# A change to a kernel

A Trainium2 kernel in Tile. Each change is traced through the code before it is run; then its result is given, and at the end why.

## The inputs

From the reference program:

~~~python
D_MODEL = 1024
BATCH = 1
SEQ = 1024
DEPTH = 1
HEAD_DIM = 64
N_HEADS = D_MODEL // HEAD_DIM
NSA_HEADS = N_HEADS // 2
SB_HEADS = N_HEADS - NSA_HEADS
NSA_KV_GROUPS = 2
NSA_REP = NSA_HEADS // NSA_KV_GROUPS
CMP_BLOCK = 32
CMP_STRIDE = 16
CMP_HIDDEN = 256
SEL_BLOCK = 64
SEL_TOP = 8
SEL_QBLK = 32
WINDOW = 512
QBLK = 128
N_BUCKETS = 32
MAX_DISTANCE = 128
D_FF = 2816
CONV_WIDTH = 3
EPS = 1e-6
NEG_INF = -1e30
FORCED_BONUS = 1e6
NSA_WIDTH = NSA_HEADS * HEAD_DIM
SB_WIDTH = SB_HEADS * HEAD_DIM
KV_WIDTH = NSA_KV_GROUPS * HEAD_DIM
GATE_WIDTH = NSA_HEADS * 3
IN_SPLIT_SIZES = (NSA_WIDTH, KV_WIDTH, KV_WIDTH, KV_WIDTH, KV_WIDTH, KV_WIDTH, KV_WIDTH,
                  GATE_WIDTH, SB_WIDTH, SB_WIDTH, SB_WIDTH)
IN_COLS = sum(IN_SPLIT_SIZES)
kernel_name = 'hybrid_nsa_stickbreaking_convffn'
_drawn_inputs = setup_inputs
def setup_inputs(seed: int = 0) -> dict:
    key = jax.random.key(seed)
    ks = jax.random.split(key, 24)
    f32 = jnp.float32
    L = DEPTH
    def normal(k, shape, scale):
        return jax.random.normal(k, shape, f32) * scale
    def gain(k, shape):
        return 1.0 + 0.02 * jax.random.normal(k, shape, f32)
    return {
        'x': normal(ks[0], (BATCH, SEQ, D_MODEL), 1.0),
        'norm1_w': gain(ks[1], (L, D_MODEL)),
        'w_in': normal(ks[2], (L, D_MODEL, IN_COLS), D_MODEL ** -0.5),
        'cmp_pos_k': normal(ks[3], (L, CMP_BLOCK, HEAD_DIM), 0.1),
        'cmp_pos_v': normal(ks[4], (L, CMP_BLOCK, HEAD_DIM), 0.1),
        'cmp_k_w1': normal(ks[5], (L, CMP_BLOCK * HEAD_DIM, CMP_HIDDEN), (CMP_BLOCK * HEAD_DIM) ** -0.5),
        'cmp_k_w2': normal(ks[6], (L, CMP_HIDDEN, HEAD_DIM), CMP_HIDDEN ** -0.5),
        'cmp_v_w1': normal(ks[7], (L, CMP_BLOCK * HEAD_DIM, CMP_HIDDEN), (CMP_BLOCK * HEAD_DIM) ** -0.5),
        'cmp_v_w2': normal(ks[8], (L, CMP_HIDDEN, HEAD_DIM), CMP_HIDDEN ** -0.5),
        'gate_b': normal(ks[9], (L, GATE_WIDTH), 0.01),
        'nsa_out_norm_w': gain(ks[10], (L, NSA_WIDTH)),
        'sb_out_norm_w': gain(ks[11], (L, SB_WIDTH)),
        'w_out': normal(ks[12], (L, D_MODEL, D_MODEL), D_MODEL ** -0.5),
        'norm2_w': gain(ks[13], (L, D_MODEL)),
        'w_up': normal(ks[14], (L, D_MODEL, 2 * D_FF), D_MODEL ** -0.5),
        'conv_w': normal(ks[15], (L, CONV_WIDTH, 2 * D_FF), CONV_WIDTH ** -0.5),
        'conv_b': normal(ks[16], (L, 2 * D_FF), 0.01),
        'w_down': normal(ks[17], (L, D_FF, D_MODEL), D_FF ** -0.5),
        'rel_bias': normal(ks[18], (N_BUCKETS, NSA_HEADS), 0.1),
        'final_norm_w': gain(ks[19], (D_MODEL,)),
    }
def setup_inputs(seed=0):
    import zlib
    import numpy as np
    out = dict(_drawn_inputs(seed))
    spreads = {}
    factors = {'cmp_pos_k': 3.007,
     'gate_b': 8.0,
     'nsa_out_norm_w': 5.094,
     'sb_out_norm_w': 5.092,
     'norm2_w': 4.769,
     'conv_b': 8.0,
     'final_norm_w': 2.848}
    for name, (base, spread) in spreads.items():
        noise = np.random.default_rng([zlib.crc32(name.encode()), seed]).standard_normal(out[name].shape)
        drawn = base * np.exp(spread * noise) if base else spread * noise
        out[name] = jnp.asarray(drawn.astype(out[name].dtype))
    for name, factor in factors.items():
        out[name] = (out[name] * factor).astype(out[name].dtype)
    return out
~~~

## The kernel

This version passes the check below. Parts that the changes do not touch are left out, as marked.

~~~python
import math
from contextlib import ExitStack
import numpy as np
import concourse.bass as bass
import concourse.tile as tile
from concourse import mybir
from concourse.masks import make_identity
F32 = mybir.dt.float32
F32R = mybir.dt.float32r
BF16 = mybir.dt.bfloat16
I32 = mybir.dt.int32
AF = mybir.ActivationFunctionType
ALU = mybir.AluOpType
AX = mybir.AxisListType
PSUM = bass.MemoryType.PSUM
DRAM = bass.MemoryType.DRAM
P = 128
T = 1024
DM = 1024
KT = DM // P
NB = T // P
HD = 64
G = 2
R = 4
NBKT = 32
MAXD = 128
NCMP = 63
FF = 2816
NF = FF // P
EPS = 1e-6
NEG = -1e30
# ... lines 32 to 38 stand in the diff
    nf = np.maximum(n, 1).astype(np.float32)
    lb = half + (np.log(nf / np.float32(half)) / np.float32(math.log(MAXD / half))
                 * np.float32(NBKT - half)).astype(np.int32)
    lb = np.minimum(lb, NBKT - 1)
# ... lines 43 to 53 stand in the diff
    def __init__(self, tc, a, ctx):
        self.tc, self.nc, self.a, self.ctx = tc, tc.nc, a, ctx
        self.n = 0
        self.turn = {}
        self.alias = {}
        self.pp = ctx.enter_context(tc.tile_pool(name="pp", bufs=2, space=PSUM))
        self.small = ctx.enter_context(tc.tile_pool(name="small", bufs=2))
        self.const = ctx.enter_context(tc.tile_pool(name="const", bufs=1))
        self.dram = ctx.enter_context(tc.tile_pool(name="dram", bufs=1, space=DRAM))
# ... lines 63 to 65 left out
    def pool(self, name, side="left"):
        return self.tc.tile_pool(name=name, bufs=1, side=side, reuse_waits="tile")
    BUFS = {"mm": 2, "z": 3, "tr": 2, "o": 1}
    def ps(self, tag):
        cyc = self.alias.get(tag)
        if cyc:
            self.turn[tag] = (self.turn.get(tag, -1) + 1) % len(cyc)
            tag = cyc[self.turn[tag]]
        return self.pp.tile([P, 512], F32, tag=tag, name=self.uid("ps_" + tag), bufs=self.BUFS[tag])
    def tl(self, pool, shape, tag, bufs=1, dt=F32):
        return pool.tile(shape, dt, tag=tag, name=self.uid(tag), bufs=bufs)
    def st(self, shape, tag, bufs=2, dt=F32):
        return self.tl(self.small, shape, tag, bufs, dt)
    def constants(self):
        nc, a, const = self.nc, self.a, self.const
        self.ident = const.tile([P, P], F32, name="ident")
        make_identity(nc, self.ident)
        self.identb = const.tile([P, P], BF16, name="identb")
        nc.vector.tensor_copy(self.identb, self.ident)
        self.ii = const.tile([P, HD], F32, name="ii")
        nc.vector.tensor_add(self.ii, self.ident[:, 0:HD], self.ident[:, HD:P])
        self.zero = const.tile([P, 1], F32, name="zero")
        nc.vector.memset(self.zero, 0.0)
        mk = const.tile([P, P], F32, name="sbmask_f")
        nc.vector.memset(mk, 0.0)
        nc.gpsimd.affine_select(mk, mk, pattern=[[-1, P]], compare_op=ALU.is_gt, fill=NEG, base=0,
                                channel_multiplier=1)
        self.sbmask = const.tile([P, P], BF16, name="sbmask")
# ... lines 94 to 118 stand in the diff
        y = self.st([P, 16], "ry", 4)[:, :n]
        t = self.st([P, 16], "rt", 4)[:, :n]
        nc.vector.tensor_scalar(v, ss, scale, EPS, op0=ALU.mult, op1=ALU.add)
        nc.vector.tensor_scalar(y.bitcast(I32), v.bitcast(I32), -0.5, 1597463007.0, op0=ALU.mult, op1=ALU.add)
        for _ in range(3):
            nc.vector.scalar_tensor_tensor(t, y, -0.5, v, op0=ALU.mult, op1=ALU.mult)
            nc.vector.tensor_mul(t, t, y)
            nc.vector.scalar_tensor_tensor(y, t, 1.5, y, op0=ALU.add, op1=ALU.mult)
        return y
    def evac_hl(self, hi, lo, src, scale=None):
        nc = self.nc
        if scale is None:
            nc.scalar.activation(hi, src, AF.Copy)
            nc.vector.tensor_sub(lo, src, f(hi))
        else:
            nc.scalar.activation(hi, src, AF.Copy, scale=scale)
            nc.vector.scalar_tensor_tensor(lo, src, scale, f(hi), op0=ALU.mult, op1=ALU.subtract)
    def split_w(self, raw, hi, lo):
        nc = self.nc
        nc.scalar.activation(hi, raw, AF.Copy)
        nc.gpsimd.tensor_sub(lo, raw, f(hi))
    def load_cols(self, pool, src, c0, bufs=2, rbufs=2, parts=1):
        out = []
        n = KT // parts
        for i in range(parts):
            raw = self.tl(pool, [P, n, P], "wr", rbufs)
            hi = self.tl(pool, [P, n, P], "wh", bufs, F32R)
            lo = self.tl(pool, [P, n, P], "wl", bufs, F32R)
            self.nc.sync.dma_start(raw, src.rearrange("(k p) c -> p k c", p=P)[:, i * n:(i + 1) * n, c0:c0 + P])
            self.split_w(raw, hi, lo)
            out += [(hi[:, k, :], lo[:, k, :]) for k in range(n)]
        return out
    def mm3(self, out, pairs, fill=None):
        for _ in self.mm3_steps(out, pairs):
            if fill is not None:
                next(fill, None)
    def mm3_steps(self, out, pairs):
        nc = self.nc
        last = len(pairs) - 1
        for i, (lh, ll, rh, rl) in enumerate(pairs):
            nc.tensor.matmul(out, lh, rh, start=(i == 0), stop=False)
            nc.tensor.matmul(out, lh, rl, start=False, stop=False)
            nc.tensor.matmul(out, ll, rh, start=False, stop=(i == last))
            yield
    def transpose_in(self, blocks, hi, lo, scales):
        for _ in self.transpose_steps(blocks, hi, lo, scales):
            pass
    def transpose_steps(self, blocks, hi, lo, scales):
        nc = self.nc
        for k in range(KT):
            pt = self.ps("tr")
            for j in range(4):
                nc.tensor.transpose(pt[:, j * P:(j + 1) * P], blocks[j][k], self.ident)
            self.evac_hl(hi(k), lo(k), pt.rearrange("p (j t) -> p j t", j=4), scales[:, k:k + 1])
            yield
    def proj_t(self, w, uh, ul, evac):
        for c in range(2):
            pm = self.ps("mm")
            s = slice(c * 512, c * 512 + 512)
            self.mm3(pm, [(w[k][0], w[k][1], uh[:, k, s], ul[:, k, s]) for k in range(KT)])
            evac(c, pm)
    def evac_q(self, places, pm):
        nc = self.nc
        for e in range(2):
            own, oth = slice(64 * e, 64 * e + 64), slice(64 - 64 * e, 128 - 64 * e)
            q = places[e]
            src = pm[own, :]
            if len(q.shape) == 3:
                src = src.rearrange("p (j t) -> p j t", j=q.shape[1])
            nc.scalar.activation(q[own], src, AF.Copy, scale=0.125)
            nc.vector.scalar_tensor_tensor(q[oth], src, 0.125, f(q[own]), op0=ALU.mult, op1=ALU.subtract)
    def evac_k(self, ka, kb, c, pm):
        nc = self.nc
        s = slice(c * 512, c * 512 + 512)
        for e in range(2):
            own, oth = slice(64 * e, 64 * e + 64), slice(64 - 64 * e, 128 - 64 * e)
            nc.scalar.activation(ka[e][own, s], pm[own, :], AF.Copy)
            nc.scalar.activation(ka[e][oth, s], pm[own, :], AF.Copy)
            nc.vector.tensor_sub(kb[e][own, s], pm[own, :], f(ka[e][own, s]))
            nc.vector.tensor_sub(kb[e][oth, s], pm[own, :], f(ka[e][own, s]))
    def head_norm(self, sq, o, out):
        for _ in self.head_norm_steps(sq, o, out):
            pass
    def head_norm_steps(self, sq, o, out):
        nc = self.nc
        n, m = o.shape[1], o.shape[2]
        nc.gpsimd.tensor_mul(sq, o, o)
        yield
        yield
        ss = self.st([P, 16], "hss", 2)
        nc.vector.tensor_reduce(ss[:, :n * m].rearrange("p (a b) -> p a b", a=n), sq, axis=AX.X, op=ALU.add)
        r = self.rstd(ss[:, :n * m], n * m, 1.0 / HD)
# ... lines 211 to 220 stand in the diff
                yield from self.mm3_steps(pm, [w[k] + (uh[:, k, s], ul[:, k, s]) for k in range(KT)])
                evac(c, pm)
# ... lines 223 to 231 stand in the diff
        for c in range(2):
            pt = self.ps("tr")
            for j in range(4):
                kb = 4 * c + j
                nc.tensor.transpose(pt[:, j * P:(j + 1) * P], vt[:, kb * P:(kb + 1) * P], self.ident)
            src = pt.rearrange("p (j h d) -> p j h d", j=4, h=2)
            for e in range(2):
                v = V[e][:, 4 * c:4 * c + 4, :]
                self.evac_hl(v[:, :, 0:HD], v[:, :, HD:P], src[:, :, e, :])
        ops += [V, ka, kb_, qs]
        yield
    def sb_attend(self, p, ops, work, mx):
        osb = self.tl(work, [P, NB, 2, HD], "osb")
        units = []
        for e in range(2):
            for m in range(NB // 2):
                nk = 2 * m + 2
                u = {"e": e, "m": m, "carry": [None, None], "o": None}
                bs = list(range(nk, 0, -4))
                for b1 in bs:
                    units.append((u, max(0, b1 - 4), b1, b1 == bs[0], b1 == bs[-1]))
        aux = []
        for i in range(len(units) + self.SB_LAG):
            gens = []
            if i < len(units):
                gens.append(self.sb_front(ops, work, units[i]))
            if i >= self.SB_LAG:
                gens.append(self.sb_back(ops, work, units[i - self.SB_LAG], osb, mx, p, aux))
            while gens:
                for gen in list(gens):
                    if next(gen, self) is self:
                        gens.remove(gen)
# ... lines 264 to 267 left out
        for gen in aux:
            yield from gen
    SB_LAG = 2
    def sb_front(self, ops, work, chunk):
        nc = self.nc
        u, b0, b1, _, _ = chunk
        V, ka, kb_, qs = ops
        e, m, carry = u["e"], u["m"], u["carry"]
        A = u[b1] = self.tl(work, [P, 2, 512], "A", 4)
        for j in range(2):
            qb = 2 * m + j
            be = min(b1, qb + 1)
            w = (be - b0) * P
            n = max(w, 256)
            lq = qs[e][:, qb * P:(qb + 1) * P]
            tt = self.tl(work, [P, 513], "tt", 4)
            z = self.ps("z")
            ks = slice(b0 * P, b0 * P + n)
            diag = be == qb + 1
            nc.tensor.matmul(z[:, :n], lq, ka[e][:, ks], start=True, stop=False)
            nc.tensor.matmul(z[:, :n], lq, kb_[e][:, ks], start=False, stop=not diag)
# ... lines 289 to 292 left out
            if carry[j] is None:
# ... lines 294 to 297 left out
            nc.vector.tensor_tensor_scan(rev, rev, rev, 1.0 if carry[j] is None else carry[j],
                                         op0=ALU.mult, op1=ALU.bypass)
            carry[j] = tt[:, 0:1]
            nc.gpsimd.tensor_mul(A[:, j, 0:w], A[:, j, 0:w], tt[:, 1:w + 1])
            if be < b1:
                nc.gpsimd.memset(A[:, j, w:w + P], 0.0)
            yield
    def sb_back(self, ops, work, chunk, osb, mx, p, aux):
        nc = self.nc
        u, b0, b1, first, last = chunk
        e, m = u["e"], u["m"]
        V = ops[0][e]
# ... lines 310 to 315 stand in the diff
                for j in range(2):
                    c0 = (k0 + kk - b0) * P
                    nc.tensor.transpose(pt[:, kk * 256 + j * P:kk * 256 + (j + 1) * P], A[:, j, c0:c0 + P], self.ident)
# ... lines 319 to 331 stand in the diff
        ot = self.tl(work, [P, 256], "ot", 2)
        self.nc.scalar.activation(ot, o[:, :256], AF.Copy)
        yield
        self.finish(ot, osb[:, 2 * m:2 * m + 2, e, :])
        yield
        if m == NB // 2 - 1:
            sq = self.tl(work, [P, 513], "tt", 4)[:, 0:512].rearrange("p (b h d) -> p b h d", h=1, d=HD)
            yield from self.head_norm_steps(
                sq, osb[:, :, e:e + 1, :],
                mx[:, :, p * P + HD * e:p * P + HD * e + HD].rearrange("p b (h d) -> p b h d", h=1))
    def finish(self, ot, out):
        nc = self.nc
        pt = self.ps("tr")
# ... lines 345 to 386 stand in the diff
        kvc = pool.tile([P, 2, G, HD], F32, name="kvc")
        nc.sync.dma_start(kvc, self.kvc_d)
        self.kca, self.kcb = (pool.tile([P, G, 256], F32R, name=n) for n in ("kca", "kcb"))
        self.vca = pool.tile([P, G, P], F32R, name="vca")
        nc.vector.memset(f(self.kca), 0.0)
        nc.vector.memset(f(self.kcb), 0.0)
        self.evac_hl(self.kca[:, :, 0:HD], self.kcb[:, :, 0:HD], kvc[:, 0])
        self.evac_hl(self.vca[:, :, 0:HD], self.vca[:, :, HD:P], kvc[:, 1])
        self.bnear = pool.tile([P, 8, 256], F32, name="bnear")
        nc.sync.dma_start(self.bnear, self.bnear_d)
        self.bcmp = pool.tile([P, 8, 120], F32, name="bcmp")
        nc.sync.dma_start(self.bcmp, self.bcmp_d)
        self.mwin = pool.tile([P, 384], F32, name="mwin")
        nc.vector.memset(self.mwin, 0.0)
        nc.gpsimd.affine_select(self.mwin[:, :P], self.mwin[:, :P], pattern=[[1, P]], compare_op=ALU.is_gt,
                                fill=NEG, base=0, channel_multiplier=-1)
        self.score = pool.tile([P, 4, 16], F32, name="score")
        nc.vector.memset(self.score, 0.0)
        for i in range(4):
            for hf in range(2):
                cur = 2 * (i + 4) + hf
                rows = slice(64 * hf, 64 * hf + 64)
                nc.vector.memset(self.score[rows, i, 0:1], 1e6)
                nc.vector.memset(self.score[rows, i, cur - 1:cur + 1], 1e6)
                if cur < 15:
                    nc.vector.memset(self.score[rows, i, cur + 1:16], NEG)
    def compress(self, cp, wp, uh, ul):
        nc, a = self.nc, self.a
        kvc = self.tl(cp, [P, 2, G, HD], "kvc")
        nc.vector.memset(kvc, 0.0)
        for kv, c0 in enumerate((C_KC, C_VC)):
            src = self.tl(cp, [P, T], "kct")
            w = self.load_cols(wp, a["w_in"], c0, bufs=3, rbufs=2, parts=2)
# ... lines 420 to 426 stand in the diff
            pos = self.tl(cp, [32, 2, HD], "pos")
            for i in range(2):
                nc.sync.dma_start(pos[:, i, :], a[f"cmp_pos_{name}"])
            w2 = self.tl(cp, [P, 2, 2, HD], "w2")
            for i in range(2):
                nc.sync.dma_start(w2[:, :, i, :], a[f"cmp_{name}_w2"].rearrange("(t p) d -> p t d", p=P))
            pt = self.ps("tr")
            nc.tensor.transpose(pt[:, :32], pos.rearrange("p i d -> p (i d)"), self.ident[:32, :32])
            post = self.tl(cp, [P, 32], "post")
            nc.vector.tensor_copy(post, pt[:, :32])
            w1 = a[f"cmp_{name}_w1"].rearrange("(a p) h -> p a h", p=P)
            ph = self.ps("mm")
            for hb in range(2):
                blk = self.tl(cp, [P, 8, G, NCMP], "blk", 2)
                for g in range(G):
                    rows = slice(64 * g, 64 * g + 64)
                    sv = src[rows, :]
                    for par in range(2):
                        off = 16 * hb + par
                        x = bass.AP(tensor=sv.tensor, offset=sv.offset + off, ap=[sv.ap[0], [2, 8], [16, NCMP]])
                        pv = post[rows, off:16 * hb + 16:2][:, :, None].to_broadcast([64, 8, NCMP])
                        nc.vector.tensor_add(blk[64 * par:64 * par + 64, :, g, :], x, pv)
                for i in range(8):
                    if i % 2 == 0:
                        w1t = self.tl(cp, [P, 2, 256], "w1", 3)
# ... lines 452 to 457 stand in the diff
            pt = self.ps("tr")
            for t in range(2):
                nc.tensor.transpose(pt[:, 126 * t:126 * t + 126], hid[:, t * P:(t + 1) * P], self.ident[:126, :126])
            ht = self.tl(cp, [P, 2, G, P], "ht")
            nc.gpsimd.memset(ht, 0.0)
            sv = pt[:, :252].rearrange("p (t g n) -> p t g n", t=2, g=G)
            for i in range(2):
                nc.vector.tensor_copy(ht[:, :, :, 64 * i:64 * i + NCMP], sv)
            pk = self.ps("mm")
# ... lines 467 to 481 left out
    def logits(self, work, g, hp, qb, kA, kB, first, masks, near, tag, width, res):
        nc = self.nc
        L = (qb + 1 - first) * P
        nlo = max(qb - 1, 0) * P
        far = nlo - first * P
# ... lines 487 to 494 left out
        for i in range(2):
# ... lines 496 to 499 left out
            for (p0, p1) in pieces:
                n = max(p1 - p0, 256)
                k0 = first * P + p0
                z = self.ps("z")
                nc.tensor.matmul(z[:, :n], lq, kA[:, k0:k0 + n], start=True, stop=False)
                nc.tensor.matmul(z[:, :n], lq, kB[:, k0:k0 + n], start=False, stop=True)
                self.ttr(lg[i][:, p0:p1], z[:, :p1 - p0], masks(k0, k0 + p1 - p0), prev, mx[:, i, slot:slot + 1])
# ... lines 507 to 509 left out
            if i == 0:
                zn = self.ps("z")
# ... lines 512 to 523 left out
    def softmax(self, lg, mx, L, gate):
        nc = self.nc
        s = self.st([P, 2], "s", 4)
        for i in range(2):
            nc.scalar.activation(lg[i][:, :L], lg[i][:, :L], AF.Exp, scale=-1.0, bias=mx[:, i, 3:4],
                                 accum_out=s[:, i:i + 1])
            yield
        r = self.st([P, 2], "r", 4)
        nc.vector.reciprocal(r, s)
        for i in range(2):
            nc.gpsimd.tensor_scalar(lg[i][:, :L], lg[i][:, :L], r[:, i:i + 1], gate[:, i:i + 1],
                                    op0=ALU.mult, op1=ALU.mult)
            yield
# ... lines 537 to 542 stand in the diff
            for i in range(n):
                for h in range(2):
                    nc.tensor.transpose(pt[:, i * 256 + h * P:i * 256 + (h + 1) * P],
                                        lg[h][:, (i0 + i) * P:(i0 + i + 1) * P], self.ident)
# ... lines 547 to 558 stand in the diff
        lc = self.tl(work, [P, R, HD], "lc", 2)
        for h2 in range(2):
            z = self.ps("z")
            for i in range(2):
                lq = self.qn[:, qb, g * R + 2 * h2 + i, :]
                zo = z[:, i * 256:(i + 1) * 256]
# ... lines 565 to 567 left out
            nc.vector.tensor_add(lc[:, 2 * h2:2 * h2 + 2, :],
                                 z.rearrange("p (i n) -> p i n", i=2)[:, :, 0:HD],
                                 self.bcmp[:, hh:hh + 2, 56 - 8 * qb:120 - 8 * qb])
            yield
        nm = self.st([P, R], "nmc", 2)
        nc.vector.tensor_reduce(nm, lc, axis=AX.X, op=ALU.max, negate=True)
        s = self.st([P, R], "sc", 2)
        for h in range(R):
            nc.scalar.activation(lc[:, h, :], lc[:, h, :], AF.Exp, bias=nm[:, h:h + 1], accum_out=s[:, h:h + 1])
        if qb == 0:
            nc.gpsimd.affine_select(lc, lc, pattern=[[0, R], [-16, HD]], compare_op=ALU.is_ge, fill=0.0,
                                    base=-31, channel_multiplier=1)
        r = self.st([P, R], "rc", 2)
# ... lines 581 to 584 left out
        if qb >= 4:
            isum = self.st([P, 65], "isum", 2)
            nc.vector.memset(isum[:, 0:1], 0.0)
            nc.vector.tensor_reduce(isum[:, 1:65], lc.rearrange("p h n -> p n h"), axis=AX.X, op=ALU.add)
            imp = self.st([P, 16], "imp", 2)
# ... lines 590 to 617 left out
        pt = self.ps("tr")
        for h in range(R):
            nc.tensor.transpose(pt[:, h * P:(h + 1) * P], f(pc[:, h, :]), self.ident)
        ph = self.tl(work, [P, 512], "pch", 2, F32R)
# ... lines 622 to 624 left out
    def sparse(self, work, mxs):
# ... lines 626 to 628 left out
        cmp_of, rows, acc = {}, {}, {}
        aux = []
        on = {}
        def drain(gen):
            for _ in gen:
                pass
        def front(job):
# ... lines 636 to 638 left out
            if br == "win":
                first = max(qb - 4, 0)
# ... lines 641 to 648 left out
        def middle(job):
            lg, mx, L, gate, _ = rows[job]
            yield from self.softmax(lg, mx, L, gate)
        def back(job):
            qb, g, hp, br = job
            lg, _, L, _, first = rows.pop(job)
            if br == "win":
                o = acc[(qb, g, hp)] = self.ps("o")
                ph = cmp_of[(qb, g)][3]
# ... lines 658 to 663 left out
        def rest(qb, g, hp, o):
# ... lines 665 to 672 left out
            if g == 1 and hp == 1:
                nrm = self.tl(self.nt, [P, 512], "nb", 2).rearrange("p (o h d) -> p o h d", o=1, d=HD)
# ... lines 675 to 710 left out
        for gen in aux:
# ... lines 712 to 718 left out
        for k0 in self.KORDER[::2]:
# ... lines 720 to 739 left out
    def out_first(self, work, mxs):
# ... lines 741 to 752 left out
        for tb in range(3):
# ... lines 754 to 756 left out
        for i, k in enumerate(self.KORDER):
            for tb in range(3):
                if i == 0:
                    pms[tb] = self.ps("z")
                self.out_product(pms[tb], w, tb, [k])
                yield
            next(load, None)
# ... lines 764 to 766 left out
        for tb in range(3):
            nc.vector.tensor_add(mxs[:, tb, :], pms[tb], mxs[:, tb, :])
        for tb in range(3, NB):
            pm = self.ps("z")
            for k in self.KORDER:
                self.out_product(pm, w, tb, [k])
                yield
            nc.vector.tensor_add(mxs[:, tb, :], pm, mxs[:, tb, :])
    MID, LAG = 1, 3
    def row_transpose(self, rows, out):
        nc = self.nc
        pt = self.ps("tr")
        for k in range(4):
            nc.tensor.transpose(pt[:, k * P:(k + 1) * P], rows[:, k * P:(k + 1) * P], self.ident)
        src = pt.rearrange("p (k t) -> p k t", k=4)
        self.evac_hl(out[:, 0:4, :], out[:, 4:8, :], src)
    def run(self):
        nc, a, tc, ctx = self.nc, self.a, self.tc, self.ctx
        self.constants()
        hr = ctx.enter_context(self.pool("hright", "right"))
        mxs = hr.tile([P, NB, 512], F32, name="mxs")
        st_u = ExitStack()
        up = st_u.enter_context(self.pool("up"))
        uh = up.tile([P, KT, T], F32R, name="uh")
# ... lines 791 to 819 stand in the diff
                        fill = self.sb_project(p + 1, wp, stk[1 - p % 2], vp, uh, ul, nxt)
                    else:
# ... lines 822 to 829 stand in the diff
            st_a.close()
            st_b.close()
        nq = ctx.enter_context(self.pool("nq", "right"))
        self.qn = nq.tile([P, NB, 8, P], F32R, name="qn")
        self.nt = ctx.enter_context(self.pool("nt", "right"))
        self.mts = nq.tile([P, NB, 8, P], F32R, name="mts")
# ... lines 836 to 838 left out
        nsap = st_attn.enter_context(self.pool("nsap", "right"))
        self.vs = nsap.tile([P, NB, G, P], F32R, name="vs")
        self.vw = nsap.tile([P, NB, G, P], F32R, name="vw")
        self.gates = nsap.tile([P, NB, 24], F32, name="gates")
        w_in = a["w_in"]
        with self.pool("wv") as wv:
            for src, ka, kb in ((C_KW, self.kwa, self.kwb), (C_KS, self.ksa, self.ksb)):
                self.proj_t(self.load_cols(wp, w_in, src, bufs=3, parts=2), uh, ul,
                            lambda c, pm, ka=ka, kb=kb: self.evac_k(ka, kb, c, pm))
            self.project_v(wv, uh, ul)
            for p in range(4):
                self.proj_t(self.load_cols(wp, w_in, C_QN + p * P, bufs=3, parts=2), uh, ul,
                            lambda c, pm, p=p: self.evac_q(
                                [self.qn[:, 4 * c:4 * c + 4, 2 * p + e, :] for e in range(2)], pm))
        st_u.close()
        self.alias = {"tr": ["tr", "tr", "mm"], "o": ["o", "mm"]}
        with self.pool("tabs") as tabs, self.pool("nw") as work, self.pool("lgs") as self.lgs:
            self.load_tables(tabs)
# ... lines 857 to 862 stand in the diff
        for i, sv in enumerate(src):
            nc.scalar.activation(junk, sv, AF.Square, accum_out=ss[:, i:i + 1])
        if len(src) == 2:
            nc.vector.tensor_add(ss[:, 0:1], ss[:, 0:1], ss[:, 1:2])
        return ss[:, 0:1]
    def normalise(self, src, dst):
        nc = self.nc
        r = self.rstd(self.square_sums(dst[0], src), 1, 1.0 / DM)
        for sv, dv in zip(src, dst):
            nc.vector.tensor_scalar(dv, sv, r[:, 0:1], None, op0=ALU.mult)
    def project_v(self, pool, uh, ul):
        nc, a = self.nc, self.a
        n = 2 * P + 24
        src = a["w_in"].rearrange("(k p) c -> p k c", p=P)
        hi, lo = [], []
        for i in range(2):
            h_ = pool.tile([P, 4, n], F32R, tag="wh", name=self.uid("wh"), bufs=2)
            l_ = pool.tile([P, 4, n], F32R, tag="wl", name=self.uid("wl"), bufs=2)
            for j in range(4):
# ... lines 882 to 886 left out
                hi.append(h_[:, j, :])
                lo.append(l_[:, j, :])
        gb = pool.tile([P, 24], F32, name="gb", bufs=1)
        nc.sync.dma_start(gb, a["gate_b"].rearrange("(o c) -> o c", o=1).to_broadcast([P, 24]))
        for tb in range(NB):
            pm = self.ps("mm")
            s = slice(tb * P, (tb + 1) * P)
            self.mm3(pm[:, :n], [(uh[:, k, s], ul[:, k, s], hi[k], lo[k]) for k in range(KT)])
# ... lines 895 to 899 left out
    def mlp(self, mxs):
# ... lines 901 to 907 left out
        blocks = []
# ... lines 909 to 915 left out
        fill = None
        with self.pool("wo") as wo:
# ... lines 918 to 924 left out
            for tb in range(NB):
                pm = self.ps("mm")
# ... lines 927 to 932 left out
                if tb == 3:
                    fill = self.transpose_steps(blocks, lambda k: half(k, 0, 0), lambda k: half(k, 0, 1), self.w_norm2)
                    blocks = []
# ... lines 936 to 940 left out
    def ffn(self, h, half, ffw, between):
        nc, a, tc = self.nc, self.a, self.tc
        with self.pool("ff") as ff, ExitStack() as st_fd:
# ... lines 944 to 947 left out
            rows = []
            def up(i):
# ... lines 950 to 956 left out
                for gv, c in order:
                    fill = None
                    if i == 0:
                        if (gv, c) == (1, 0):
                            fill = between
# ... lines 962 to 967 left out
                    pm = self.ps("mm")
# ... lines 969 to 998 left out
            def down(fs, tbs, last=False):
                for tb in tbs:
# ... lines 1001 to 1007 left out
                    if last:
                        y = self.tl(ffw, [P, KT, P], "wr", 2).rearrange("p k c -> p (k c)")
                        ss = self.square_sums(self.tl(self.nt, [P, 512], "na", 2), [h[i][:, tb, :] for i in range(2)])
# ... lines 1011 to 1013 left out
            def finish(tb, y, ss):
                r = self.rstd(ss, 1, 1.0 / DM)
                for i in range(2):
# ... lines 1017 to 1020 left out
                    else:
                        nc.vector.scalar_tensor_tensor(y[:, cs], h[i][:, tb, :], r[:, 0:1], fnw[:, cs],
                                                       op0=ALU.mult, op1=ALU.mult)
                nc.sync.dma_start(a["out"][tb * P:(tb + 1) * P, :], y)
            early, late = range(NB // 2), range(NB // 2, NB)
# ... lines 1026 to 1038 left out
            down(range(NF - 4, NF), range(6, NB), True)
            finish(*rows.pop(0))
_INS = ["x", "norm1_w", "w_in", "cmp_pos_k", "cmp_pos_v", "cmp_k_w1", "cmp_k_w2", "cmp_v_w1", "cmp_v_w2",
        "gate_b", "nsa_out_norm_w", "sb_out_norm_w", "w_out", "norm2_w", "w_up", "conv_w", "conv_b",
# ... lines 1043 to 1046 left out
        Kern(tc, aps, ctx).run()
def kernel(**inputs):
    import concourse.bacc as bacc
    from concourse.bass_utils import run_bass_kernel_spmd
    nc = bacc.Bacc("TRN2", target_bir_lowering=False, num_devices=1)
    arrays, aps = {}, {}
# ... lines 1053 to 1060 stand in the diff
    with tile.TileContext(nc) as tc:
        emit(tc, aps)
    r = run_bass_kernel_spmd(nc, [arrays], core_ids=[0])
    return r.results[0]["out_d"].reshape(1, T, DM)
~~~

## The check

Each version is built for the chip and then run in the instruction-level simulator with its race detector on. The run must end, and the outputs must be finite and agree with the reference within bounds. A version can fail by a data race, a semaphore race, a deadlock, NaN or inf, wrong values, a read of memory that it has not written, or a refusal by the build. The simulator fills memory that was never written with NaN and refuses most reads of bytes that still belong to an earlier tile. Tile gives a tile its slot at its first write; tiles of one tag take their slots in the order in which the code first writes them, while other ready work may be reordered; a deadlock over slots is found when the kernel is built.

## Change 1, to the kernel above

~~~diff
--- before.py
+++ after.py
@@ -32,7 +32,8 @@
 C_QN, C_KC, C_VC, C_KS, C_VS, C_KW, C_VW, C_G = 0, 512, 640, 768, 896, 1024, 1152, 1280
 C_QS, C_KSB, C_VSB = 1304, 1816, 2328
 NOH1 = 383
-M_LO, M_HI = -10, 7
+PACE = (0.85, 1.1)
+M_LO, M_HI = -9, 7
 def _bucket(dist):
     n = np.maximum(dist, 0)
     half = NBKT // 2
@@ -43,11 +44,7 @@
     return np.where(n < half, n, lb)
 def _shape_constants():
     b1 = _bucket(np.arange(NOH1) - 127)
-    oh1 = (b1[None, :] == np.arange(NBKT)[:, None]).astype(np.float32)
-    m = np.arange(M_LO, M_HI)
-    b2 = _bucket(np.arange(P)[None, :] - 16 * m[:, None] - 31)
-    oh2 = (b2[None] == np.arange(NBKT)[:, None, None]).astype(np.float32)
-    return oh1, np.ascontiguousarray(oh2.reshape(NBKT, -1))
+    return (b1[None, :] == np.arange(NBKT)[:, None]).astype(np.float32)
 def f(ap):
     return ap.bitcast(F32)
 class Kern:
@@ -94,25 +91,29 @@
         nc.vector.tensor_copy(self.sbmask, mk)
     def columns(self, stage):
         nc, a = self.nc, self.a
-        rows = stage.tile([44, 4, P], F32, name="cw_rows")
-        for i in range(3):
-            nc.sync.dma_start(rows[:, i, :], a["conv_w"][i].rearrange("(r p) -> r p", p=P))
-        nc.sync.dma_start(rows[:, 3, :], a["conv_b"].rearrange("(r p) -> r p", p=P))
-        nrm = stage.tile([8, 3, P], F32, name="nrm_rows")
+        nrm = self.tl(stage, [P, T], "KA", 2)[0:8, 0:3 * P].rearrange("q (i p) -> q i p", i=3)
         nc.sync.dma_start(nrm[:, 0, :], a["norm1_w"].rearrange("(r p) -> r p", p=P))
         nc.sync.dma_start(nrm[0:4, 1, :], a["nsa_out_norm_w"].rearrange("(r p) -> r p", p=P))
         nc.sync.dma_start(nrm[4:8, 1, :], a["sb_out_norm_w"].rearrange("(r p) -> r p", p=P))
         nc.sync.dma_start(nrm[:, 2, :], a["norm2_w"].rearrange("(r p) -> r p", p=P))
         pt = self.ps("tr")
         for i in range(3):
-            nc.tensor.transpose(pt[:, 176 + 8 * i:184 + 8 * i], nrm[:, i, :], self.ident[:8, :8])
-        for i in range(4):
-            nc.tensor.transpose(pt[:, 44 * i:44 * i + 44], rows[:, i, :], self.ident[:44, :44])
+            nc.tensor.transpose(pt[:, 8 * i:8 * i + 8], nrm[:, i, :], self.ident[:8, :8])
         self.cols = self.const.tile([P, 200], F32, name="cols")
-        nc.vector.tensor_copy(self.cols, pt[:, :200])
+        nc.vector.tensor_copy(self.cols[:, 176:200], pt[:, :24])
         self.w_norm1 = self.cols[:, 176:184]
         self.w_onorm = self.cols[:, 184:192]
         self.w_norm2 = self.cols[:, 192:200]
+        yield
+        rows = self.tl(stage, [P, T], "KB", 2)[0:44, 0:4 * P].rearrange("q (i p) -> q i p", i=4)
+        for i in range(3):
+            nc.sync.dma_start(rows[:, i, :], a["conv_w"][i].rearrange("(r p) -> r p", p=P))
+        nc.sync.dma_start(rows[:, 3, :], a["conv_b"].rearrange("(r p) -> r p", p=P))
+        yield
+        pt = self.ps("tr")
+        for i in range(4):
+            nc.tensor.transpose(pt[:, 44 * i:44 * i + 44], rows[:, i, :], self.ident[:44, :44])
+        nc.vector.tensor_copy(self.cols[:, :176], pt[:, :176])
     def rstd(self, ss, n, scale):
         nc = self.nc
         v = self.st([P, 16], "rv", 4)[:, :n]
@@ -211,10 +212,11 @@
         rv = r[:, :n * m].rearrange("p (a b) -> p a b", a=n)
         yield
         nc.gpsimd.tensor_mul(out, o, rv[:, :, :, None].to_broadcast([P, n, m, HD]))
-    def sb_project(self, p, wp, stk, vp, uh, ul, ops):
+    def sb_project(self, p, wp, stk, vp, uh, ul, ops, qpool=None):
         nc, a = self.nc, self.a
-        def steps(c0, evac):
-            w = self.load_cols(wp, a["w_in"], c0 + p * P, bufs=3, rbufs=2, parts=2)
+        def steps(c0, evac, pool=wp):
+            w = self.load_cols(pool, a["w_in"], c0 + p * P, bufs=3 if pool is wp else 2, rbufs=2, parts=2)
+            yield
             for c in range(2):
                 pm = self.ps("mm")
                 s = slice(c * 512, c * 512 + 512)
@@ -223,9 +225,16 @@
                 yield
         ka = [self.tl(stk, [P, T], "KA", 2, F32R) for _ in range(2)]
         kb_ = [self.tl(stk, [P, T], "KB", 2, F32R) for _ in range(2)]
-        yield from steps(C_KSB, lambda c, pm: self.evac_k(ka, kb_, c, pm))
+        keys = steps(C_KSB, lambda c, pm: self.evac_k(ka, kb_, c, pm))
         qs = [self.tl(stk, [P, T], "QS", 2, F32R) for _ in range(2)]
-        yield from steps(C_QS, lambda c, pm: self.evac_q([q[:, c * 512:c * 512 + 512] for q in qs], pm))
+        queries = steps(C_QS, lambda c, pm: self.evac_q([q[:, c * 512:c * 512 + 512] for q in qs], pm), qpool or wp)
+        if qpool:
+            for gen in (keys, queries):
+                for _ in range(KT + 2):
+                    next(gen)
+                    yield
+        yield from keys
+        yield from queries
         vt = self.tl(vp, [P, T], "vt")
         yield from steps(C_VSB, lambda c, pm: nc.scalar.activation(vt[:, c * 512:c * 512 + 512], pm, AF.Copy))
         V = [self.tl(vp, [P, NB, P], "V", 3, F32R) for _ in range(2)]
@@ -310,6 +319,14 @@
         if first:
             u["o"] = self.ps("o")
         o, A = u["o"], u[b1]
+        def product(k0, ph, pl):
+            for kk in range(2):
+                kb = k0 + kk
+                s = slice(kk * 256, kk * 256 + 256)
+                nc.tensor.matmul(o[:, :256], V[:, kb, :], ph[:, s], start=(first and k0 == b1 - 2 and kk == 0),
+                                 stop=False)
+                nc.tensor.matmul(o[:, :256], V[:, kb, :], pl[:, s], start=False, stop=(kb == 1))
+        ready = None
         for k0 in range(b1 - 2, b0 - 1, -2):
             pt = self.ps("tr")
             for kk in range(2):
@@ -319,13 +336,14 @@
             ph = self.tl(work, [P, 512], "ph", 3, F32R)
             pl = self.tl(work, [P, 512], "pl", 3, F32R)
             self.evac_hl(ph, pl, pt)
-            for kk in range(2):
-                kb = k0 + kk
-                s = slice(kk * 256, kk * 256 + 256)
-                nc.tensor.matmul(o[:, :256], V[:, kb, :], ph[:, s], start=(first and k0 == b1 - 2 and kk == 0),
-                                 stop=False)
-                nc.tensor.matmul(o[:, :256], V[:, kb, :], pl[:, s], start=False, stop=(kb == 1))
-            yield
+            yield
+            if ready:
+                product(*ready)
+                yield
+            ready = (k0, ph, pl)
+        yield
+        product(*ready)
+        yield
         if last:
             aux.append(self.sb_rest(work, o, osb, mx, p, e, m))
     def sb_rest(self, work, o, osb, mx, p, e, m):
@@ -345,42 +363,36 @@
         for j in range(2):
             nc.tensor.matmul(pt[:, j * HD:(j + 1) * HD], ot[:, j * P:(j + 1) * P], self.ii, start=True, stop=True)
         nc.vector.tensor_copy(out, pt[:, :2 * HD].rearrange("p (j d) -> p j d", j=2))
-    def bias_tables(self, tmp):
+    def bias_tables(self, stage):
         nc, a = self.nc, self.a
-        rb = tmp.tile([NBKT, 8], F32, name="rb")
-        r31 = tmp.tile([NBKT, 8], F32, name="r31")
-        oh1 = tmp.tile([NBKT, NOH1], F32, name="oh1")
-        oh2 = tmp.tile([NBKT, (M_HI - M_LO) * P], F32, name="oh2")
+        t = self.tl(stage, [P, T], "QS", 2)
+        rb, r31, oh1, g = t[:NBKT, 0:8], t[:NBKT, 8:16], t[:NBKT, 16:16 + NOH1], t[:8, 512:512 + NOH1]
         nc.sync.dma_start(rb, a["rel_bias"])
         nc.sync.dma_start(r31, a["rel_bias"][NBKT - 1:NBKT, :].to_broadcast([NBKT, 8]))
         nc.sync.dma_start(oh1, a["oh1"])
-        nc.sync.dma_start(oh2, a["oh2"])
-        nc.vector.tensor_sub(rb, rb, r31)
-        pg = self.ps("tr")
+        nc.gpsimd.tensor_sub(rb, rb, r31)
+        pg = self.ps("z")
         nc.tensor.matmul(pg[:8, :NOH1], rb, oh1, start=True, stop=True)
-        g = tmp.tile([8, NOH1], F32, name="g")
-        nc.vector.tensor_copy(g, pg[:8, :NOH1])
-        nc.vector.memset(g[:, :127], NEG)
+        nc.gpsimd.memset(g[:, :127], NEG)
+        nc.scalar.activation(g[:, 127:], pg[:8, 127:NOH1], AF.Copy)
         gd = self.dram.tile([8, NOH1], F32, name="gd")
         nc.sync.dma_start(gd, g)
-        brev = tmp.tile([P, 8, 256], F32, name="brev")
-        nc.sync.dma_start(brev, bass.AP(tensor=gd.tensor, offset=gd.offset, ap=[[1, P], [NOH1, 8], [1, 256]]))
-        bnear = tmp.tile([P, 8, 256], F32, name="bnear0")
-        nc.vector.tensor_copy(bnear, brev[:, :, ::-1])
+        brev = [self.tl(stage, [P, T], tag, 2).rearrange("p (h j) -> p h j", h=4) for tag in ("KA", "KB")]
+        for i in range(2):
+            nc.sync.dma_start(brev[i], bass.AP(tensor=gd.tensor, offset=gd.offset + 4 * i * NOH1,
+                                                 ap=[[1, P], [NOH1, 4], [1, 256]]))
+        yield
         self.bnear_d = self.dram.tile([P, 8, 256], F32, name="bnear_d")
-        nc.sync.dma_start(self.bnear_d, bnear)
-        pb = self.ps("tr")
-        nm = M_HI - M_LO
-        for i in range(nm):
-            nc.tensor.matmul(pb[:, 8 * i:8 * i + 8], oh2[:, i * P:(i + 1) * P], rb, start=True, stop=True)
-        bcmp = tmp.tile([P, 8, 120], F32, name="bcmp0")
-        nc.vector.memset(bcmp, 0.0)
-        nc.vector.memset(bcmp[:, :, 56 + M_HI:], NEG)
-        v = bcmp[:, :, 56 + M_LO:56 + M_HI]
-        nc.vector.tensor_copy(v, pb[:, :8 * nm].rearrange("p (m h) -> p h m", h=8))
-        nc.gpsimd.affine_select(v, v, pattern=[[0, 8], [-16, nm]], compare_op=ALU.is_ge, fill=NEG,
-                                base=-16 * M_LO - 31, channel_multiplier=1)
         self.bcmp_d = self.dram.tile([P, 8, 120], F32, name="bcmp_d")
+        bcmp = self.tl(stage, [P, T], "KB", 2)[:, :960].rearrange("p (h m) -> p h m", h=8)
+        nc.gpsimd.memset(bcmp, 0.0)
+        nc.gpsimd.memset(bcmp[:, :, 56 + M_HI:], NEG)
+        for i, tag in enumerate(("QS", "KA")):
+            hs = slice(4 * i, 4 * i + 4)
+            bnear = self.tl(stage, [P, T], tag, 2).rearrange("p (h j) -> p h j", h=4)
+            nc.vector.tensor_copy(bnear, brev[i][:, :, ::-1])
+            nc.sync.dma_start(self.bnear_d[:, hs, :], bnear)
+            nc.gpsimd.tensor_copy(bcmp[:, hs, 56 + M_LO:56 + M_HI], brev[i][:, :, 240::-16])
         nc.sync.dma_start(self.bcmp_d, bcmp)
     def load_tables(self, pool):
         nc = self.nc
@@ -420,7 +432,7 @@
             for c in range(2):
                 pm = self.ps("mm")
                 s = slice(c * 512, c * 512 + 512)
-                self.mm3(pm, [w[k] + (uh[:, k, s], ul[:, k, s]) for k in range(KT)])
+                yield from self.mm3_steps(pm, [w[k] + (uh[:, k, s], ul[:, k, s]) for k in range(KT)])
                 nc.scalar.activation(src[:, s], pm, AF.Copy)
                 yield
             name = "kv"[kv]
@@ -452,6 +464,7 @@
                         nc.sync.dma_start(w1t, w1[:, 8 * hb + i:8 * hb + i + 2, :])
                     nc.tensor.matmul(ph[:126, :256], blk[:, i].rearrange("p g n -> p (g n)"), w1t[:, i % 2, :],
                                      start=(hb == 0 and i == 0), stop=(hb == 1 and i == 7))
+                    yield
                 yield
             hid = self.tl(cp, [126, 256], "hid")
             nc.scalar.activation(hid, ph[:126, :256], AF.Gelu_apprx_tanh)
@@ -537,6 +550,13 @@
     def pv(self, work, o, lg, L, V, first, last):
         nc = self.nc
         nk = L // P
+        def product(i0, n, ph, pl):
+            for i in range(n):
+                s = slice(i * 256, i * 256 + 256)
+                nc.tensor.matmul(o[:, :256], V[:, first + i0 + i, :], ph[:, s], start=False, stop=False)
+                nc.tensor.matmul(o[:, :256], V[:, first + i0 + i, :], pl[:, s], start=False,
+                                 stop=(last and i0 + i == nk - 1))
+        ready = None
         for i0 in range(0, nk, 2):
             n = min(2, nk - i0)
             pt = self.ps("tr")
@@ -547,12 +567,13 @@
             ph = self.tl(work, [P, 512], "ph", 3, F32R)
             pl = self.tl(work, [P, 512], "pl", 3, F32R)
             self.evac_hl(ph[:, :n * 256], pl[:, :n * 256], pt[:, :n * 256])
-            for i in range(n):
-                s = slice(i * 256, i * 256 + 256)
-                nc.tensor.matmul(o[:, :256], V[:, first + i0 + i, :], ph[:, s], start=False, stop=False)
-                nc.tensor.matmul(o[:, :256], V[:, first + i0 + i, :], pl[:, s], start=False,
-                                 stop=(last and i0 + i == nk - 1))
-            yield
+            yield
+            if ready:
+                product(*ready)
+            ready = (i0, n, ph, pl)
+        yield
+        product(*ready)
+        yield
     def compressed(self, work, g, qb, res):
         nc = self.nc
         gates = self.gates[:, qb, :].rearrange("p (g r b) -> p g r b", g=G, r=R)[:, g]
@@ -791,29 +812,16 @@
         ul = up.tile([P, KT, T], F32R, name="ul")
         wp = st_u.enter_context(self.pool("wp"))
         with self.pool("sbv", "right") as vp:
-            with self.pool("xin") as xin, self.pool("xtab", "right") as xtab:
-                self.columns(xtab)
-                blocks = []
-                for tb in range(NB):
-                    xt = self.tl(xin, [P, DM], "x", 4)
-                    nc.sync.dma_start(xt, a["x"][tb * P:(tb + 1) * P, :])
-                    un = self.tl(xin, [P, DM], "un", 4)
-                    self.normalise([xt], [un])
-                    blocks.append([un[:, k * P:(k + 1) * P] for k in range(KT)])
-                    if tb % 4 == 3:
-                        s = slice((tb - 3) * P, (tb + 1) * P)
-                        self.transpose_in(blocks, lambda k: uh[:, k, s].rearrange("p (j t) -> p j t", j=4),
-                                          lambda k: ul[:, k, s].rearrange("p (j t) -> p j t", j=4), self.w_norm1)
-                        blocks = []
             st_b, st_a = ExitStack(), ExitStack()
             stk = [None, st_b.enter_context(self.pool("stkb", "right"))]
-            with self.pool("btab") as btab:
-                self.bias_tables(btab)
             stk[0] = st_a.enter_context(self.pool("stka", "right"))
+            ops = []
+            with self.pool("xin") as xin:
+                proj = self.sb_project(0, wp, stk[0], vp, uh, ul, ops, xin)
+                self.load_norm(xin, vp, mxs, uh, ul, proj, stk[1])
+                for _ in proj:
+                    pass
             with self.pool("sbw") as work:
-                ops = []
-                for _ in self.sb_project(0, wp, stk[0], vp, uh, ul, ops):
-                    pass
                 for p in range(4):
                     nxt = []
                     if p < 3:
@@ -822,8 +830,12 @@
                         st_a.close()
                         cp = st_a.enter_context(self.pool("cmp", "right"))
                         fill = self.compress(cp, wp, uh, ul)
+                    due = 0.0
                     for _ in self.sb_attend(p, ops, work, mxs):
-                        next(fill, None)
+                        due += PACE[p == 3]
+                        while due >= 1.0:
+                            due -= 1.0
+                            next(fill, None)
                     for _ in fill:
                         pass
                     ops = nxt
@@ -857,6 +869,49 @@
             self.sparse(work, mxs)
         st_attn.close()
         self.mlp(mxs)
+    def load_norm(self, xin, vp, mxs, uh, ul, proj, stage):
+        nc, a = self.nc, self.a
+        xs = [mxs[:, 2 * tb:2 * tb + 2, :].rearrange("p a b -> p (a b)") for tb in range(NB // 2)]
+        xs += [self.tl(xin, [P, DM], "x", 4) for tb in range(NB // 2)]
+        for tb in range(NB // 2):
+            nc.sync.dma_start(xs[tb], a["x"][tb * P:(tb + 1) * P, :])
+        columns = self.columns(stage)
+        next(columns)
+        next(proj)
+        for tb in range(NB // 2, NB):
+            nc.sync.dma_start(xs[tb], a["x"][tb * P:(tb + 1) * P, :])
+        def rows(tbs):
+            n = len(tbs)
+            ss = self.st([P, 4], "ss4", 3)
+            for i, tb in enumerate(tbs):
+                junk = self.tl(vp, [P, T], "vt")
+                nc.scalar.activation(junk, xs[tb], AF.Square, accum_out=ss[:, i:i + 1])
+            r = self.rstd(ss[:, :n], n, 1.0 / DM)
+            for i, tb in enumerate(tbs):
+                nc.vector.tensor_scalar(xs[tb], xs[tb], r[:, i:i + 1], None, op0=ALU.mult)
+        def transposes(c):
+            s = slice(c * 512, c * 512 + 512)
+            return self.transpose_steps([[xs[4 * c + j][:, k * P:(k + 1) * P] for k in range(KT)] for j in range(4)],
+                                        lambda k: uh[:, k, s].rearrange("p (j t) -> p j t", j=4),
+                                        lambda k: ul[:, k, s].rearrange("p (j t) -> p j t", j=4), self.w_norm1)
+        rows([0, 1])
+        rows([2, 3])
+        for k, _ in enumerate(transposes(0)):
+            if k == 2:
+                rows([4, 5, 6, 7])
+            if k > 0:
+                next(proj)
+        tables = self.bias_tables(stage)
+        next(tables)
+        next(columns)
+        for _ in range(3):
+            next(proj)
+        for _ in transposes(1):
+            next(proj)
+        for _ in range(KT):
+            next(proj)
+        next(columns, None)
+        next(tables, None)
     def square_sums(self, junk, src):
         nc = self.nc
         ss = self.st([P, 2], "ss", 4)
@@ -1053,8 +1108,7 @@
     for name in _INS:
         v = np.asarray(inputs[name])
         arrays[name + "_d"] = np.ascontiguousarray(v if name in _WHOLE else v[0])
-    oh1, oh2 = _shape_constants()
-    arrays["oh1_d"], arrays["oh2_d"] = oh1, oh2
+    arrays["oh1_d"] = _shape_constants()
     for name, v in arrays.items():
         aps[name[:-2]] = nc.dram_tensor(name, v.shape, mybir.dt.from_np(v.dtype), kind="ExternalInput").ap()
     aps["out"] = nc.dram_tensor("out_d", (T, DM), F32, kind="ExternalOutput").ap()
~~~

### Trace

**Step 1, the hunks in order.**
- `M_LO` goes from -10 to -9. `PACE` is new. `oh2` goes, and `oh1` stays.
- `columns` becomes a generator. It stages in tags `KA`/`KB` of `stage`, and `cols` is written in two parts.
- `sb_project` gains `qpool`, a yield after each load, and a split order of keys and queries.
- `sb_back` and `pv` issue each product one transpose group late, with `ph`/`pl` at 3 slots.
- `bias_tables` stages in `QS`/`KA`/`KB`, uses PSUM tag `z`, and derives `bcmp` from `brev`.
- `compress` gains yields.
- `run` and `load_norm` put x rows 0..3 in `mxs` and rows 4..7 in `xin`, with junk in `vt`. Projection steps are interleaved with transposes, and fill is paced.
- `kernel` uploads one constant.

**Step 2, the compressed table.** `brev[p,h,j] = g[h,p+j]`, and `g` index n stands for distance n-127. `240::-16` gives j = 240, 224, ..., 0, which is 16 elements. The destination `56 + M_LO:56 + M_HI` is 47:63, also 16.
- The old distance is p-16m-31. At m=-9 that is p+113, and j=240 gives p+113.
- At m=0, j=96 gives p-31. At m=6, j=0 gives p-127. All agree.
- The dropped m=-10 has distance p+129, bucket 31, so its bias minus `r31` is 0. The memset supplies 0 there.
- Negative distances are NEG through `g[:, :127]`. From index 63 on, the distance is at most 127-143, and NEG is memset.

The largest index read is 127+255=382, below 383. Heads 4..7 start at `4 * i * NOH1`, which is right.

**Step 3, legality in `bias_tables`.** `rb` occupies 0:8, `r31` 8:16, `oh1` 16:399 and `g` 512:895 of one 1024-wide tile, so they are disjoint. GpSimd touches only SBUF here: the subtract, the memsets and the copy from `brev`. The PSUM read of `pg` is `nc.scalar.activation(g[:, 127:], pg[:8, 127:NOH1]...)`, on ScalarE, which the Trainium skill's PSUM page lets read PSUM, unlike GpSimd. The output is 383 fp32, inside one bank.

**Step 4, `columns`.** Row group 1 of `nrm` is filled by rows 0:4 and 4:8, so all 8×384 values are written. The transposes fill `pt` 0:24, copied to 176:200, so `w_norm1` exists before `transposes(0)`. Later, 4×44=176 columns fill 0:176. The third `next(columns, None)` performs that, well before the MLP.

**Step 5, slots of `stage`.** Could `bcmp` wait on `brev[1]`, which it must itself read?
- First writes in `KB` are `brev[1]`, `rows`, `bcmp`. At `bcmp`, `rows` has been read by its four transposes, traced earlier in `next(columns, None)`.
- The allocator takes slots from a free pool, so `bcmp` takes the slot of `rows`. A strict rotation would choose the slot of `brev[1]` and close a cycle, but a free pool is what is described.
- `KA`: `nrm`, `brev[0]`, `bnear` for i=1. The slot of `nrm` is free after its transposes.
- `QS`: `t`, then `bnear` for i=0. Two slots suffice.

Pair 1's keys come later, when every staging tile has had its last reader.

**Step 6, does a projection read `uh` before it is written?** `steps` yields 1 after the load, 8 for a column half and 1 after the evacuation: 10 = `KT + 2`.
- Call 1 loads the key weights.
- During `transposes(0)`, k=1 gives call 2 (product k=0) and k=7 gives call 8 (product k=6). `uh` is written through k each time.
- The three calls after `next(columns)` are 9 (product 7), 10 (evacuation) and 11 (query load).
- `transposes(1)` gives calls 12..19, query products 0..7 on the first half, already complete.
- Of the last eight, call 20 evacuates queries, and 21..27 are key products 0..6 on the second half. All of `transposes(1)` precedes them.

No early read exists. The `mm` tiles are opened one after another, each evacuated before the next.

**Step 7, the x buffers.** `mxs[:, 2 * tb:2 * tb + 2, :]` for tb=0..3 covers 0..7 as 1024 contiguous values. Attention output goes to `mx` later, and the transposes' reads are earlier accesses of the same tile, so the overwrite is ordered. Rows 4..7 use exactly 4 `x` slots. `rows` is called with 2, 2 and 4 entries, and `ss4` has width 4 and 3 slots. Eight `junk` tiles take the single `vt` slot in turn with no reader, and the real `vt` is written after them. In-place scaling reads `r` from `rstd`'s `y`, with 4 slots for 3 calls.

**Step 8, weights and space.** Queries use `xin` with 2 hi and 2 lo tiles, exactly two parts, while keys hold 2 of 3 in `wp`. The value weights are traced after both finish. `xin` holds 16 KiB of x and 12 KiB of weights. `sbw` stands over the same pools with A 16, tt 8, ph/pl 12 and osb 4 KiB, already larger, so it sets the peak.

**Step 9, delayed products.** For b0=4, b1=8: group 6 is transposed, then group 4, product(6), product(4). Start is set only for k0=6, kk=0 of the first chunk, and stop at kb=1. A 2-block chunk makes one pair and one product after the loop. At most two `ph` are live, against three slots. In `pv` with nk=5 the groups are (0,2), (2,2), (4,1). The last stop is at 4=nk-1, and `n` travels in the tuple. The final product precedes generator end in both, so `sb_rest` is appended after all writes of `o`.

**Step 10, could pacing deadlock on `V`?** `V` has 3 slots, and new `V[1]` needs old `V[0]` released. An early request could hold both `tr` banks. The V block begins after 57 fill yields (three of 19). At 0.85 per step that is about 68 attention steps. With fronts of 2 yields and backs of 3 or 5, head e=0 ends near step 38 if the hidden loop yields once per round (lines 264 to 267 are left out). Old `V[0]` is then finished. Later leftovers are drained after attention. `A` holds three live chunks against 4 slots.

**Step 11, `compress`.** The added yields stand between matmuls of `ph` or of `pm`, each its own `mm` tile. `w1t` has 3 slots and is used over two products. `mm3_steps` has the same operands as before. Its pool replaces `stka`, whose last user is pair 2, and pair 3 reads `stk[1]`.

**Step 12, weighing.** No fault follows from the printed lines. The riskiest new access is the interleaved key projection's read of `uh`, closed by `if k > 0: next(proj)` and the counts of step 6. Next is the `KB` reuse, closed by the transposes of `rows` before `next(tables, None)`. Residual doubt lies in the left-out loop lines and slot choice. The forecast is a pass.

Verdict before the run: it passes the check (chance of passing: 83 in 100).

### Result

The version passed the check.

## Why change 1 passed

A near version read memory that it had not written, or went out of bounds:

~~~text
RuntimeError: Attempt to read data for sbuf tensor uh_91 (id: 13) accessed memory that's uninitialized
~~~

From that version to this one:

~~~diff
--- before.py
+++ after.py
@@ -217,4 +217,5 @@
         def steps(c0, evac, pool=wp):
             w = self.load_cols(pool, a["w_in"], c0 + p * P, bufs=3 if pool is wp else 2, rbufs=2, parts=2)
+            yield
             for c in range(2):
                 pm = self.ps("mm")
@@ -230,5 +231,5 @@
         if qpool:
             for gen in (keys, queries):
-                for _ in range(KT + 1):
+                for _ in range(KT + 2):
                     next(gen)
                     yield
@@ -899,10 +900,10 @@
             if k == 2:
                 rows([4, 5, 6, 7])
-            if k > 1:
+            if k > 0:
                 next(proj)
         tables = self.bias_tables(stage)
         next(tables)
         next(columns)
-        for _ in range(2):
+        for _ in range(3):
             next(proj)
         for _ in transposes(1):
~~~

The place most easily broken is the projection generator, which starts before anything has been written to `uh`. `load_norm` calls `next(proj)` right after the first `next(columns)`, ahead of `rows` and `transposes(0)`. The added `yield` after `load_cols` makes that call stop once the key weights are loaded.

In the near version that yield is absent. The same call therefore runs on into `mm3_steps` and traces the three matmuls of k=0, two reading `uh[:, 0, 0:512]` and one reading `ul[:, 0, 0:512]`, before any `evac_hl` has written them. The message names `uh_91` as uninitialized, which fits. The exact instruction is likely, since the message does not print it. The rule comes from the code and the message: Tile orders accesses that have been traced, so a read traced before its first writer has nothing to wait for.

With the yield, call 1 only loads. Calls 2 to 8, at k=1 to 7 of `transposes(0)`, run products 0 to 6, each after its own k is written. Call 9 is product 7, call 10 the evacuation and call 11 the query load. Calls 12 to 19 read only the first half of `uh`. Calls 21 to 27 read the second half, after `transposes(1)` has ended.

On a chip. No chip run of this version is shown, and a pass in the simulator leaves that open.

The trace in hindsight. The forecast was right. Step 6 decided it: it counts 10 yields per first half and finds that call 1 only loads; the recount agrees through call 27. Step 10 rested on the left-out loop lines of `sb_attend`, stated with an "if". Step 5 rested on the allocator taking any free slot. The pass settles that neither deadlocks in this build; the hidden yield count itself stays unseen.

To carry over. When a generator's work is interleaved with the code that writes its input, run the very first `next` by hand and list everything it does before its first `yield`. Then check for each later call that the slice it reads has already been written in code order.
